# A change to a kernel

A Trainium2 kernel in Tile. Each change is traced through the code before it is run; then its result is given, and at the end why.

## The inputs

From the reference program:

~~~python
D_MODEL = 1024
BATCH = 1
SEQ = 2048
DEPTH = 1
CHUNK = 64
D_MLSTM = D_MODEL // 2
D_POOL = D_MODEL - D_MLSTM
N_HEADS = 4
HEAD_DIM = D_MLSTM // N_HEADS
CONV_WIDTH = 4
POOL_WINDOWS = (2, 4, 8, 16)
N_POOL_GROUPS = len(POOL_WINDOWS)
POOL_GROUP_DIM = D_POOL // N_POOL_GROUPS
N_EXPERT_GROUPS = 4
EXPERTS_PER_GROUP = 8
N_EXPERTS = N_EXPERT_GROUPS * EXPERTS_PER_GROUP
TOP_K = 2
D_EXPERT = D_MODEL // 2
MOE_BLOCK = 128
EPS = 1e-6
COL_U = 0
COL_V = COL_U + D_MLSTM
COL_O = COL_V + D_MLSTM
COL_I = COL_O + D_MLSTM
COL_F = COL_I + N_HEADS
COL_P = COL_F + N_HEADS
IN_COLS = COL_P + D_POOL
kernel_name = "hybrid_mlstm_pool_hmoe_block"
_drawn_inputs = setup_inputs
def setup_inputs(seed: int = 0) -> dict:
    key = jax.random.key(seed)
    ks = jax.random.split(key, 28)
    L = DEPTH
    def nrm(k, shape, scale):
        return jax.random.normal(k, shape, jnp.float32) * scale
    return {
        'x': nrm(ks[0], (BATCH, SEQ, D_MODEL), 1.0),
        'c': nrm(ks[1], (BATCH, D_MODEL), 1.0),
        'ada_w': nrm(ks[2], (L, D_MODEL, 6 * D_MODEL), D_MODEL ** -0.5),
        'ada_b': nrm(ks[3], (L, 6 * D_MODEL), 0.02),
        'norm1_g': 1.0 + nrm(ks[4], (L, D_MODEL), 0.02),
        'w_in': nrm(ks[5], (L, D_MODEL, IN_COLS), D_MODEL ** -0.5),
        'conv_w': nrm(ks[6], (L, CONV_WIDTH, D_MLSTM), CONV_WIDTH ** -0.5),
        'conv_b': nrm(ks[7], (L, D_MLSTM), 0.02),
        'w_q': nrm(ks[8], (L, N_HEADS, HEAD_DIM, HEAD_DIM), HEAD_DIM ** -0.5),
        'w_k': nrm(ks[9], (L, N_HEADS, HEAD_DIM, HEAD_DIM), HEAD_DIM ** -0.5),
        'b_igate': nrm(ks[10], (L, N_HEADS), 0.1),
        'b_fgate': jnp.linspace(3.0, 6.0, N_HEADS, dtype=jnp.float32)[None, :] + nrm(ks[11], (L, N_HEADS), 0.1),
        'mlstm_norm_g': 1.0 + nrm(ks[12], (L, D_MLSTM), 0.02),
        'mlstm_skip': 1.0 + nrm(ks[13], (L, D_MLSTM), 0.1),
        'w_pool': nrm(ks[14], (L, N_POOL_GROUPS, POOL_GROUP_DIM, POOL_GROUP_DIM), POOL_GROUP_DIM ** -0.5),
        'b_pool': nrm(ks[15], (L, D_POOL), 0.02),
        'pool_scale': 1.0 + nrm(ks[16], (L, D_POOL), 0.1),
        'w_out': nrm(ks[17], (L, D_MODEL, D_MODEL), D_MODEL ** -0.5),
        'norm2_g': 1.0 + nrm(ks[18], (L, D_MODEL), 0.02),
        'w_router_group': nrm(ks[19], (L, D_MODEL, N_EXPERT_GROUPS), D_MODEL ** -0.5),
        'b_router_group': nrm(ks[20], (L, N_EXPERT_GROUPS), 0.01),
        'w_router_expert': nrm(ks[21], (L, D_MODEL, N_EXPERTS), D_MODEL ** -0.5),
        'b_router_expert': nrm(ks[22], (L, N_EXPERTS), 0.01),
        'w_expert_gate': nrm(ks[23], (L, N_EXPERTS, D_MODEL, D_EXPERT), D_MODEL ** -0.5),
        'w_expert_up': nrm(ks[24], (L, N_EXPERTS, D_MODEL, D_EXPERT), D_MODEL ** -0.5),
        'w_expert_down': nrm(ks[25], (L, N_EXPERTS, D_EXPERT, D_MODEL), D_EXPERT ** -0.5),
        'final_g': 1.0 + nrm(ks[26], (D_MODEL,), 0.02),
    }
def setup_inputs(seed=0):
    import zlib
    import numpy as np
    out = dict(_drawn_inputs(seed))
    spreads = {}
    factors = {'b_igate': 200.0,
     'mlstm_norm_g': 3.791,
     'b_pool': 3.513,
     'b_router_group': 14.089,
     'b_router_expert': 15.047,
     'final_g': 21.64,
     'norm2_g': 2.682}
    for name, (base, spread) in spreads.items():
        noise = np.random.default_rng([zlib.crc32(name.encode()), seed]).standard_normal(out[name].shape)
        drawn = base * np.exp(spread * noise) if base else spread * noise
        out[name] = jnp.asarray(drawn.astype(out[name].dtype))
    for name, factor in factors.items():
        out[name] = (out[name] * factor).astype(out[name].dtype)
    return out
~~~

## The kernel

This version passes the check below. Parts that the changes do not touch are left out, as marked.

~~~python
from contextlib import ExitStack
import concourse.bass as bass
import concourse.tile as tile
from concourse import mybir
from concourse.bass import ds
from concourse._compat import with_exitstack
F32 = mybir.dt.float32
F32R = mybir.dt.float32r
BF16 = mybir.dt.bfloat16
I32 = mybir.dt.int32
AF = mybir.ActivationFunctionType
OP = mybir.AluOpType
AX = mybir.AxisListType
PSUM = bass.MemoryType.PSUM
DRAM = bass.MemoryType.DRAM
P = 128
T = 2048
D = 1024
DM = 512
NH = 4
DH = 128
EPS = 1e-6
NE = 32
NGR = 4
EPG = 8
DE = 512
KT = D // P
CH = 512
NT = CH // P
NC = T // CH
CAP = T
FAR = 1.0e38
COL_U, COL_V, COL_O, COL_I, COL_P = 0, 512, 1024, 1536, 1544
WINDOWS = (2, 4, 8, 16)
# ... lines 35 to 41 stand in the diff
    return bass.AP(tensor=ap.tensor, offset=ap.offset, ap=[[0, parts], [1, n]])
@with_exitstack
def body(ctx, tc, x, c, ada_w, ada_b, norm1_g, w_in, conv_w, conv_b, w_q, w_k, b_igate, b_fgate,
         mlstm_norm_g, mlstm_skip, w_pool, b_pool, pool_scale, w_out, norm2_g, w_rg, b_rg, w_re, b_re,
         w_eg, w_eu, w_ed, final_g, out):
    nc = tc.nc
    V, S, G, PE, SP = nc.vector, nc.scalar, nc.gpsimd, nc.tensor, nc.sync
    x2 = x.rearrange("b s d -> (b s) d")
    o2 = out.rearrange("b s d -> (b s) d")
    dram = ctx.enter_context(tc.tile_pool(name="dram", bufs=1, space=DRAM))
    acc = dram.tile([T, D], F32, name="acc")
    h2d = dram.tile([T, D], F32, name="h2d")
    table = dram.tile([NE * CAP, 2], F32, name="table")
    const = ctx.enter_context(tc.tile_pool(name="const", bufs=1))
    ident = const.tile([P, P], F32, name="ident")
    V.memset(ident, 1.0)
    G.affine_select(ident, ident, pattern=[[-1, P]], compare_op=OP.is_equal, fill=0.0, base=0, channel_multiplier=1)
# ... lines 59 to 62 left out
    G.iota(base_e, pattern=[[CAP, NE]], base=0, channel_multiplier=0, allow_small_or_imprecise_dtypes=True)
    carry = const.tile([P, NE], F32, name="carry")
    V.memset(carry, 0.0)
    slots = const.tile([P, NB, 2, NE], F32, name="slots")
# ... lines 67 to 72 left out
    rank_at = [0] * NE
    for at, n, first_rank, step in ((slice(0, 2), 2, NE - 1, -1), (slice(2, NE, 2), NE // 2 - 1, NE // 2 - 1, 1),
                                    (slice(NE - 1, NE), 1, 0, 1), (slice(3, NE - 1, 4), NE // 4 - 1, 1, 1),
                                    (slice(5, NE, 4), NE // 4 - 1, NE // 2 - 2, -1)):
        rank_at[at] = [first_rank + step * i for i in range(n)]
        for b in range(NB):
            G.iota(place[:, b, at], pattern=[[step, n]], base=first_rank, channel_multiplier=0,
                   allow_small_or_imprecise_dtypes=True)
    def full_at(q):
# ... lines 82 to 89 stand in the diff
        tok = slots[:, b, 0, cols]
        pin(V.tensor_scalar(gix[b][:, cols], tok, float(T - 1), None, op0=OP.min))
        pin(V.tensor_copy(six[b][:, cols], tok))
    hx = ctx.enter_context(tc.tile_pool(name="hx", bufs=1))
    sel = const.tile([P, 2, NE], F32, name="sel")
# ... lines 95 to 99 left out
    cnt_p = const.tile([1, NE], I32, name="cnt_p")
# ... lines 101 to 105 left out
    def rsqrt(pool, v, shape, name, pin=lambda i: i):
# ... lines 107 to 109 left out
        for _ in range(3):
            pin(V.scalar_tensor_tensor(t, v, -0.5, y, op0=OP.mult, op1=OP.mult))
            pin(V.tensor_tensor(t, t, y, op=OP.mult))
            pin(V.scalar_tensor_tensor(y, t, 1.5, y, op0=OP.add, op1=OP.mult))
        return y
    def split(hi, lo, src, lo_eng=None):
        i = S.activation(hi, src, AF.Copy)
        j = (lo_eng or V).tensor_tensor(lo, src, hi.bitcast(F32), op=OP.subtract)
# ... lines 118 to 124 stand in the diff
            return self.pools[self.of_tag.get(tag, 2)].tile(shape, dtype, name=name, tag=tag, bufs=bufs)
    class Banks:
        pool = None
        def tile(self, shape, dtype, name, tag=None, bufs=1):
            return self.pool.tile(shape, dtype, name=name, tag=tag or name, bufs=bufs) if self.pool else big(shape)
    wb, ps = Tiles(), Banks()
# ... lines 131 to 133 left out
    raws, units, xgs, loads, gathers, scats = {}, {}, {}, [], [], []
    def load(e):
        if e >= NE:
            return
        q = nc.values_load((ids if e > 1 else first_ids)[0:1, e:e + 1], engines=(mybir.EngineType.SP,), min_val=0,
                           max_val=NE - 1)
        eg, eu = (a[ds(q, 1)].rearrange("a p j n -> (a p) j n") for a in (egw, euw))
        ed = edw[ds(q, 1)].rearrange("a p s n -> (a p) s n")
        for m, src in enumerate((eg, eu)):
            for h in range(2):
                raw = hx.tile([P, 4, 512], F32, name="eraw", tag="h", bufs=4)
                loads.append(SP.dma_start(raw, src[:, h * 4:h * 4 + 4, :]))
                raws[e, m, 2 * h], raws[e, m, 2 * h + 1] = raw[:, 0:2, :], raw[:, 2:4, :]
                yield
        for q in range(4):
            raw = hx.tile([P, 1, D], F32, name="eraw", tag="whi" if q < 2 else "wlo", bufs=2)
# ... lines 150 to 156 stand in the diff
        if e >= NE:
# ... lines 158 to 170 stand in the diff
        if e >= NE:
            return
        xg = xgs[e, 1] if b == 2 else hx.tile([P, D], F32, name="xg", tag=f"wraw{b}") if e or b else \
            wb.tile([P, D], F32, name="xg", tag="elo03")
        r = T if e or b else T - CH
        at = bass.IndirectOffsetOnAxis(ap=at_of(gix, gix_0, e, b)[0:n], axis=0)
        gathers.append(keep(G.indirect_dma_start(out=xg[0:n], out_offset=None, in_=h2d[0:r, :], bounds_check=r - 1,
                                                 oob_is_err=False, in_offset=at)))
        xgs[e, b] = xg
    def gather_further(e):
        if e < NE and full_at(e):
            gather(e, 1)
        elif e < NE and half_at(e):
            gather(e, 1, SR)
    def x_t(e, b):
        xg = xgs[e, b]
        n = "" if b == 0 else "i"
        xh = wb.tile([P, KT, P], F32R, name="xh" + n, bufs=1)
        xl = wb.tile([P, KT, P], F32R, name="xl" + n, bufs=1)
        for q in range(2):
            p_ = ps.tile([P, 4, P], F32, name="pxt", tag="pxt", bufs=2)
            for j in range(4):
                PE.transpose(p_[:, j, :], xg[:, q * 4 + j::KT], ident)
            s = slice(q * 4, q * 4 + 4)
            keep(S.activation(xh[:, s, :], p_, AF.Copy))
            keep(V.tensor_tensor(xl[:, s, :], p_, xh[:, s, :].bitcast(F32), op=OP.subtract))
        return xh, xl
    def mm3(out_, ah, al, bh, bl, first, last):
# ... lines 199 to 226 stand in the diff
        def turn(self, h):
            p_ = ps.tile([P, 2, P], F32, name="pat", bufs=1)
            for j in range(2):
                PE.transpose(p_[:, j, :], self.a[:, (2 * h + j) * P:(2 * h + j + 1) * P], ident)
            s = slice(2 * h, 2 * h + 2)
            keep(S.activation(self.ah[:, s, :], p_, AF.Copy))
            keep(V.tensor_tensor(self.al[:, s, :], p_, self.ah[:, s, :].bitcast(F32), op=OP.subtract))
        def down(self, k, hf):
            if hf not in self.py:
                self.py[hf] = ps.tile([P, 512], F32, name=f"py{hf}", bufs=1)
            hi, lo = units[self.e, 2, k]
            cs = slice(hf * 512, hf * 512 + 512)
# ... lines 239 to 245 stand in the diff
        def add(self):
            at = bass.IndirectOffsetOnAxis(ap=at_of(six, six_0, self.e, self.b), axis=0)
            with ExitStack() as order:
                if not (self.e or self.b):
                    order.enter_context(tc.issue_after(scats[-1].ins))
                keep(G.indirect_dma_start(out=acc[:, :], in_=self.y, in_offset=None, bounds_check=T - 1,
                                          oob_is_err=False, out_offset=at, compute_op=OP.add))
    class Half:
        def __init__(self, e, b, at, within):
            self.e, self.b, self.at, self.within = e, b, at, within
            self.xs = wb.tile([P, KT, P], F32R, name="xs", tag="xhi", bufs=1)
            self.y = wb.tile([SR, D], F32, name="ys", tag="xli", bufs=1)
            self.a = self.y[:, 512:1024]
            self.pus, self.py, self.as_ = {}, {}, None
        def turn_x(self, i):
            p_ = ps.tile([P, 4, SR], F32, name="pxs", tag="pxt", bufs=2)
            for j in range(4):
                PE.transpose(p_[:, j, :], xgs[self.e, self.b][0:SR, i * 4 + j::KT], ident[0:SR, 0:SR])
            s = slice(i * 4, i * 4 + 4)
            keep(S.activation(self.xs[:, s, 0:SR], p_, AF.Copy))
            keep(V.tensor_tensor(self.xs[:, s, SR:P], p_, self.xs[:, s, 0:SR].bitcast(F32), op=OP.subtract))
        def mm2(self, out_, a, bh, bl, first, last):
            PE.matmul(out_, a, bh, start=first, stop=False)
            PE.matmul(out_, a, bl, start=False, stop=last)
        def added(self, out_, p_):
            keep(S.activation(out_, p_[SR:P, :], AF.Copy))
            keep(V.tensor_tensor(out_, p_[0:SR, :], out_, op=OP.add))
        def gate(self):
            self.pg = ps.tile([P, DE], F32, name="pgs", tag="py0", bufs=1)
            for k in range(KT):
                hi, lo = units[self.e, 0, k // 2]
                self.mm2(self.pg, self.xs[:, k, :], hi[:, k % 2, :], lo[:, k % 2, :], k == 0, k == KT - 1)
        def silu(self):
            for h in range(2):
                cs = slice(h * 256, h * 256 + 256)
                self.added(self.a[:, cs], self.pg[:, cs])
            for h in range(2):
                cs = slice(h * 256, h * 256 + 256)
                keep(S.activation(self.a[:, cs], self.a[:, cs], AF.Silu))
        def up(self, h, k0=0, k1=KT):
            if k0 == 0:
                self.pus[h] = ps.tile([P, 256], F32, name="pu", bufs=2)
            cs = slice(h * 256, h * 256 + 256)
            for k in range(k0, k1):
                hi, lo = units[self.e, 1, k // 2]
                self.mm2(self.pus[h], self.xs[:, k, :], hi[:, k % 2, cs], lo[:, k % 2, cs], k == 0, k == KT - 1)
        def gated(self, h):
            cs = slice(h * 256, h * 256 + 256)
            t_ = self.y[:, cs]
            self.added(t_, self.pus[h])
            keep(V.tensor_tensor(self.a[:, cs], self.a[:, cs], t_, op=OP.mult))
        def turn(self, h):
            if self.as_ is None:
                self.as_ = wb.tile([P, 4, P], F32R, name="ahl", tag="ah", bufs=1) if self.within else \
                    hx.tile([P, 4, P], F32R, name="ahl", tag="wraw1")
            p_ = ps.tile([P, 2, SR], F32, name="pas", tag="pat", bufs=1)
            for j in range(2):
                PE.transpose(p_[:, j, :], self.a[:, (2 * h + j) * P:(2 * h + j + 1) * P], ident[0:SR, 0:SR])
            s = slice(2 * h, 2 * h + 2)
            keep(S.activation(self.as_[:, s, 0:SR], p_, AF.Copy))
            keep(V.tensor_tensor(self.as_[:, s, SR:P], p_, self.as_[:, s, 0:SR].bitcast(F32), op=OP.subtract))
        def down(self, k, hf):
            if hf not in self.py:
                self.py[hf] = ps.tile([P, 512], F32, name="pys", tag=f"py{hf}", bufs=1)
            hi, lo = units[self.e, 2, k]
            cs = slice(hf * 512, hf * 512 + 512)
            self.mm2(self.py[hf], self.as_[:, k, :], hi[:, 0, cs], lo[:, 0, cs], k == 0, k == 3)
        def weigh(self, hf):
            cs = slice(hf * 512, hf * 512 + 512)
            self.added(self.y[:, cs], self.py[hf])
            keep(V.scalar_tensor_tensor(self.y[:, cs], self.y[:, cs], gts[self.b][0:SR, self.e:self.e + 1],
                                        gate_f[0:SR, cs], op0=OP.mult, op1=OP.mult))
        def add(self):
            keep(G.indirect_dma_start(out=acc[:, :], in_=self.y, in_offset=None, bounds_check=T - 1, oob_is_err=False,
                                      out_offset=bass.IndirectOffsetOnAxis(ap=self.at[0:SR, self.e:self.e + 1], axis=0),
                                      compute_op=OP.add))
# ... lines 322 to 327 stand in the diff
        A.gated(0)
        after("up0")
        A.up(1, 0, KT // 2)
        A.turn(0)
        A.up(1, KT // 2, KT)
        A.gated(1)
        after("up1")
        for hf in range(2):
            A.down(0, hf)
        A.turn(1)
        after("turn")
        for hf in range(2):
            A.down(1, hf)
        after("down")
        for k in (2, 3):
            for hf in range(2):
                A.down(k, hf)
        for hf in range(2):
            A.weigh(hf)
        if e < NE - 1:
            A.add()
        return A.y
    def half_core(e, b, after=lambda m: None):
        H = Half(e, b, six[b], True)
        for i in range(2):
            H.turn_x(i)
        H.gate()
        after("silu")
        H.silu()
        H.up(0)
        H.gated(0)
        after("up0")
        H.up(1, 0, KT // 2)
        H.turn(0)
        H.up(1, KT // 2, KT)
        H.gated(1)
        after("up1")
        H.down(0, 0)
        H.down(1, 0)
        H.turn(1)
        H.down(0, 1)
        H.down(1, 1)
        after("turn")
        for hf in range(2):
            for k in (2, 3):
                H.down(k, hf)
            H.weigh(hf)
        after("down")
        if e < NE - 1:
            H.add()
# ... lines 378 to 384 stand in the diff
        after("gate")
        A.gate(KT // 2, KT)
        A.silu()
        H.gate()
        after("silu")
        A.up(0)
        A.gated(0)
        H.silu()
        A.up(1, 0, KT // 2)
        A.turn(0)
        A.up(1, KT // 2, KT)
        A.gated(1)
        after("up0")
        H.up(0, 0, KT // 2)
# ... lines 399 to 407 stand in the diff
        A.weigh(0)
        after("turn")
        for k in range(2):
            A.down(k, 1)
        H.turn(1)
        for k in (2, 3):
            A.down(k, 1)
        A.weigh(1)
        A.add()
        after("down")
        for hf in range(2):
            for k in range(4):
                H.down(k, hf)
            H.weigh(hf)
        H.add()
    lst = const.tile([1, 2 * NE + 1], I32, name="llist")
    def late_blocks(lp):
        nb = lp.tile([1, NE], F32, name="lnb")
        inc = lp.tile([1, NE], F32, name="linc")
        one = lp.tile([1, NE], F32, name="lone")
        jj = lp.tile([1, NE], F32, name="ljj")
# ... lines 429 to 435 stand in the diff
                if half_at(q) == half_at(r[0]) and full_at(q) == full_at(r[0]) and (len(r) == 1 or q - r[-1] == r[1] - r[0]):
                    r.append(q)
                    break
            else:
                runs.append([q])
# ... lines 441 to 445 left out
        for b in range(1, CAP // P):
            for r, at in runs if b < NB else [(None, slice(0, NE))]:
                if r and b == 1 and full_at(r[0]):
                    continue
                least = P + SR if r and b == 1 and half_at(r[0]) else b * P
                keep(V.scalar_tensor_tensor(nb[:, at], cnts[0:1, at], float(least), nb[:, at], op0=OP.is_gt, op1=OP.add))
                yield
        keep(V.tensor_tensor_scan(inc, one, nb, 0.0, op0=OP.mult, op1=OP.add))
        yield
        end, before = slice(NE - 1, NE), slice(NE - 2, NE - 1)
        keep(V.tensor_scalar(ej[:, 0:1], inc[:, end], 0.0, None, op0=OP.is_gt))
        yield
        for b in range(NB):
            keep(V.scalar_tensor_tensor(nb[:, end], cnts[0:1, end], float(b * P), nb[:, end], op0=OP.is_gt, op1=OP.add))
            yield
        keep(V.scalar_tensor_tensor(inc[:, end], nb[:, end], ej[:, 0:1], inc[:, before], op0=OP.mult, op1=OP.add))
        yield
        keep(V.tensor_scalar(jj, base_e[0:1, :], 1.0 / CAP, None, op0=OP.mult))
# ... lines 464 to 466 left out
        keep(V.tensor_reduce(ej, le, axis=AX.X, op=OP.add))
# ... lines 468 to 472 left out
        for r, at in runs:
# ... lines 474 to 477 left out
        keep(V.tensor_tensor(nb, nb, one, op=OP.add))
# ... lines 479 to 488 left out
        keep(V.tensor_reduce(jj, le, axis=AX.X, op=OP.add))
        yield
        keep(V.tensor_tensor(bj, bj, jj, op=OP.subtract))
# ... lines 492 to 499 left out
    lt = actx_l.enter_context(tc.tile_pool(name="lt", bufs=2, side="right"))
    small = actx_l.enter_context(tc.tile_pool(name="small", bufs=2, side="right"))
    psa = actx_l.enter_context(tc.tile_pool(name="ps", bufs=4, space=PSUM))
# ... lines 503 to 507 left out
    with ExitStack() as actx:
        wl = actx.enter_context(tc.tile_pool(name="wl", bufs=1, side="right"))
        actx_e = ctx.enter_context(ExitStack())
        wk = actx_e.enter_context(tc.tile_pool(name="wk", bufs=2))
        ca = actx_e.enter_context(tc.tile_pool(name="ca", bufs=1))
        def x1_tile(name, t):
            return (lt if t % NT > 1 else wl).tile([P, D], F32, name=name, tag="x1", bufs=2)
# ... lines 515 to 624 left out
        raw_q, unit_q, again = [], [], []
# ... lines 626 to 640 left out
        def prepare():
            raw, left = raw_q.pop(0)
            if -8 <= left < -4:
                hi = wb.tile(list(raw.shape), F32R, name="whi", tag=f"ehi1{left + 8}")
                lo = wb.tile(list(raw.shape), F32R, name="wlo", tag=f"elo1{left + 8}")
            else:
                hi = hx.tile(list(raw.shape), F32R, name="whi", tag="whi", bufs=2)
                lo = hx.tile(list(raw.shape), F32R, name="wlo", tag="wlo", bufs=2)
# ... lines 649 to 677 left out
        def in_v(ch, vh, ifc):
            w = 264 if vh == 0 else 256
            pb = [big([P, w]) for _ in range(NT)]
            for kh in range(2):
                hi, lo = next_unit()
# ... lines 683 to 693 left out
        def in_w(evac):
            pb = [big([P, CH]) for _ in range(2)]
            for kh in range(2):
                hi, lo = next_unit()
# ... lines 698 to 714 left out
        def out_w(ch, hf, tiles, ss, need_y, kept):
            cs = slice(hf * 512, hf * 512 + 512)
# ... lines 717 to 719 left out
            for n, kk in enumerate((2, 3, 0, 1)):
                if n == 2:
                    need_y()
                hi, lo = kept.pop(0) if kept else next_unit()
# ... lines 724 to 741 left out
            for t in tiles:
# ... lines 743 to 747 left out
                    x1s[ch, t] = x1_tile("x1", t)
                x1 = x1s[ch, t]
# ... lines 750 to 770 left out
            def parts(j, hf):
                hh, hl = hhs[j // HK][:, j % HK, :], hls[j // HK][:, j % HK, :]
                if ch:
                    V.tensor_copy(hh, hf)
                    V.tensor_tensor(hl, hf, hh.bitcast(F32), op=OP.subtract)
                else:
                    b = B1[:, j:j + 1]
                    first(V.tensor_scalar(hh, hf, b, None, op0=OP.add))
                    first(V.scalar_tensor_tensor(hl, hf, b, hh.bitcast(F32), op0=OP.add, op1=OP.subtract))
# ... lines 780 to 1168 left out
            e0 = small.tile([P, 2], F32, name="e0", bufs=1)
# ... lines 1170 to 1234 left out
        def rank():
            t_ = lt.tile([NE, 4 + NB, NE], F32, name="key", tag="t2k", bufs=2)
# ... lines 1237 to 1301 left out
        for _ in range(KT):
            next(a1)
        for _ in range(3):
            next(b1)
        for _ in a1:
            pass
        for _ in range(KT):
            next(h0)
        for _ in range(KT - 3):
# ... lines 1311 to 1317 left out
        for _ in b1:
            pass
        for _ in range(HK):
            next(h0)
        ahead(2)
        for _ in h0:
# ... lines 1324 to 1326 left out
        for w in (w_q, w_k):
            t_ = lt.tile([P, NH, DH], F32, name="wqk", tag="t2k", bufs=2)
# ... lines 1329 to 1332 left out
        for w in wqk:
# ... lines 1334 to 1336 left out
            t_ = wk.tile([P, NH, P], F32, name="wqkt", tag="t2k2", bufs=2)
# ... lines 1338 to 1354 left out
        first(V.tensor_tensor(bps, bp, pscl, op=OP.mult))
# ... lines 1356 to 1365 left out
        G.affine_select(pen, pen, pattern=[[1, P]], compare_op=OP.is_ge, fill=1.0e30, base=0, channel_multiplier=-1)
        upper = lt.tile([P, P], BF16, name="upper", bufs=1)
        V.memset(upper, 1.0)
        G.affine_select(upper, upper, pattern=[[1, P]], compare_op=OP.is_gt, fill=0.0, base=0, channel_multiplier=-1)
# ... lines 1370 to 1374 left out
        G.iota(i128, pattern=[[1, P]], base=0, channel_multiplier=0, allow_small_or_imprecise_dtypes=True)
        i32m = i128[:, 0:NE]
        iott = lt.tile([P, T // P], F32, name="iott", bufs=1)
        G.iota(iott, pattern=[[P, T // P]], base=0, channel_multiplier=1, allow_small_or_imprecise_dtypes=True)
# ... lines 1379 to 1390 left out
        for ch in range(NC):
# ... lines 1392 to 1435 left out
            def need_y():
# ... lines 1437 to 1442 left out
                if ch == NC - 1:
                    actx_e.close()
                    wb.pools[0] = mctx.enter_context(tc.tile_pool(name="w0", reuse_waits="tile", bufs=1))
# ... lines 1446 to 1457 left out
            if ch == NC - 1:
                for _ in first_load:
                    pass
                for m in range(2):
                    split_w(0, m)
                for _ in range(4):
                    next(second_load)
# ... lines 1465 to 1468 left out
        gather(0, 1)
        with tc.issue_after(gathers[-1].ins):
            for _ in last_scatter[0]:
                pass
        fetch_slots()
    with mctx:
        wb.pools[1] = mctx.enter_context(tc.tile_pool(name="w1", reuse_waits="tile", bufs=1))
        x0 = x_t(0, 0)
        split_w(0, 2)
        for _ in second_load:
            pass
        with tc.issue_after(last_logits[0].ins):
            core(0, 0, x0)
        actx_l.close()
        cm = wb.pools[2] = mctx.enter_context(tc.tile_pool(name="cm", reuse_waits="tile", bufs=1, side="right"))
        ps.pool = mctx.enter_context(tc.tile_pool(name="psm", reuse_waits="tile", bufs=2, space=PSUM))
        late = late_blocks(cm)
        dyn = slice(1, NE)
        def turn_slots():
            tb = of_order["tb"]
            tp = ps.tile([P, 2, NB * NE], F32, name="ptb", tag="pat", bufs=1)
# ... lines 1490 to 1493 left out
            tp = of_order["tp"].rearrange("p v (b e) -> p b v e", b=NB)
            keep(V.tensor_copy(slots[:, :, :, dyn], tp[:, :, :, dyn]))
            indices(0, dyn, keep)
        six_h = cm.tile([P, NE], I32, name="six_h")
# ... lines 1498 to 1504 stand in the diff
        def fetch_rows(t_):
            r = len(rows_) * P
            SP.dma_start(t_, acc[r:r + P, :])
            rows_.append(t_)
        def squares(xs, name="ssf"):
            ss = cm.tile([P, len(xs)], F32, name=name, bufs=2)
            for i, x_ in enumerate(xs):
                jf = hx.tile([P, D], BF16, name="jf", tag="wraw0")
# ... lines 1513 to 1527 left out
        def norm_rows(*tiles, eng=V):
            for j in tiles:
                scaled(rows_[j], roots_of[j // 4 * 4], j % 4, eng)
                SP.dma_start(o2[j * P:(j + 1) * P, :], rows_[j])
# ... lines 1532 to 1539 stand in the diff
            keep(G.indirect_dma_start(out=x_, out_offset=None, in_=acc[:, :], bounds_check=T - 1, oob_is_err=False,
                                      in_offset=bass.IndirectOffsetOnAxis(ap=gix[b][:, q:q + 1], axis=0)))
        def add_again(b):
            keep(V.tensor_tensor(again[b], again[b], last_y[b], op=OP.add))
        def store_again(b):
            q = NE - 1
            return keep(G.indirect_dma_start(out=o2, out_offset=bass.IndirectOffsetOnAxis(ap=six[b][:, q:q + 1], axis=0),
# ... lines 1547 to 1559 stand in the diff
                        fetch_rows(hx.tile([P, D], F32, name="xf", tag=tag, bufs=2))
                for i in range(2):
                    room_again(i)
                    fetch_again(i)
            elif (b, m) == (0, "down"):
                norm_squares(0)
            elif (b, m) == (0, "end"):
                norm_roots(0)
# ... lines 1568 to 1573 stand in the diff
                norm_rows(5, eng=G)
                norm_rows(4)
            elif (b, m) == (1, "up1"):
                norm_rows(6)
                norm_rows(7, eng=G)
            elif (b, m) == (1, "turn"):
                add_again(0)
                norm_squares(12)
            elif (b, m) == (1, "down"):
# ... lines 1583 to 1619 stand in the diff
                    gather(1, 0)
                elif e == 0 and m == "up0":
                    place_further()
                if e == NE - 4 and m == "silu":
                    for _ in late:
# ... lines 1625 to 1690 stand in the diff
        fetch_again(2)
        lds, (cnt,) = nc.values_load_multi_w_load_instructions(cnt_p[0:1, NE - 1:NE], min_val=0, max_val=CAP,
                                                               bass_reorder=False)
        for i in lds:
            if i.ins.engine != mybir.EngineType.SP:
                keep(i)
        firsts = []
        def rest(m):
            if m == "silu":
                again[3] = squares([again[i] for i in range(2)], "ssa")
                norm_roots(12)
                norm_rows(8, 10)
                norm_rows(13, 15, eng=G)
            elif m == "up0":
                again[3] = roots(again[3], 2, "rsa")
            elif m == "up1":
                norm_rows(12)
            elif m == "turn":
                norm_rows(14)
                for i in range(2):
                    scaled(again[i], again[3], i, (V, G)[i])
            elif m == "down":
                stored = [store_again(b) for b in range(2)]
                tc.declare_no_dep(stored[1].ins, stored[0].ins, reason="an expert has a token once")
                firsts.extend(stored)
        with tc.If(cnt > 2 * P) as much:
            with tc.If(cnt > 2 * P + SR) as more:
                y = core(NE - 1, 2, x_t(NE - 1, 2), rest)
                keep(V.tensor_tensor(again[2], again[2], y, op=OP.add))
            with more.Else():
                y = half_core(NE - 1, 2, rest)
                keep(V.tensor_tensor(again[2][0:SR], again[2][0:SR], y, op=OP.add))
            scaled(again[2], roots(squares([again[2]], "ssc"), 1, "rsc"), 0)
# ... lines 1724 to 1729 left out
        for _ in late:
            pass
    n_late = nc.values_load(lst[0:1, 2 * NE:2 * NE + 1], min_val=0, max_val=NE)
    with tc.If(n_late > 0):
        with ExitStack() as lctx:
            lb = lctx.enter_context(tc.tile_pool(name="lb", bufs=1))
            lw = lctx.enter_context(tc.tile_pool(name="lw", bufs=2))
            ps = lctx.enter_context(tc.tile_pool(name="psl", bufs=1, space=PSUM))
# ... lines 1738 to 1743 left out
            with tc.For_i(0, n_late, 1) as j:
                qv = nc.values_load(lst[0:1, ds(j, 1)], engines=(mybir.EngineType.SP,), min_val=0, max_val=NE - 1)
                ev = nc.values_load(ids[0:1, ds(qv, 1)], engines=(mybir.EngineType.SP,), min_val=0, max_val=NE - 1)
                bv = nc.values_load(lst[0:1, ds(j + NE, 1)], engines=(mybir.EngineType.SP,), min_val=0,
                                    max_val=CAP // P - 1)
# ... lines 1749 to 1759 left out
                xh = lb.tile([P, KT, P], F32R, name="lxh")
                xl = lb.tile([P, KT, P], F32R, name="lxl")
# ... lines 1762 to 1768 left out
                def part(src, k, n):
                    raw = lw.tile([P, 1, 512], F32, name="lraw")
                    SP.dma_start(raw, src[ds(ev, 1), :, k * 512:(k + 1) * 512].rearrange("a p n -> p a n"))
                    hi = lw.tile([P, 512], F32R, name="lhi")
                    lo = lw.tile([P, 512], F32R, name="llo")
# ... lines 1774 to 1776 left out
                for m, src in enumerate((wgr, wur)):
                    for k in range(KT):
                        hi, lo = part(src, k, 512)
# ... lines 1780 to 1788 left out
                ah = lb.tile([P, 4, P], F32R, name="lah")
                al = lb.tile([P, 4, P], F32R, name="lal")
# ... lines 1791 to 1793 left out
                for hf in range(2):
                    cs = slice(hf * 512, hf * 512 + 512)
                    py = ps.tile([P, 512], F32, name="lpy")
                    for k in range(4):
                        hi, lo = part(wdr, 2 * k + hf, 512)
# ... lines 1799 to 1805 left out
        with ExitStack() as fctx:
            fp = fctx.enter_context(tc.tile_pool(name="fp", reuse_waits="tile", bufs=3))
# ... lines 1808 to 1811 left out
                xt_ = fp.tile([P, n, D], F32, name="xf", bufs=4)
# ... lines 1813 to 1827 left out
def kernel(**inputs):
# ... lines 1829 to 1835 left out
    for name in _INS:
        a = _np.ascontiguousarray(inputs[name])
        arrays[f"in_{name}_dram"] = a
        args.append(nc.dram_tensor(f"in_{name}_dram", a.shape, _mybir.dt.from_np(a.dtype), kind="ExternalInput").ap())
    for i, (shape, dtype) in enumerate(_OUTS):
        dt = _mybir.dt.from_np(_np.dtype(dtype))
        args.append(nc.dram_tensor(f"out_{i}_dram", shape, dt, kind="ExternalOutput").ap())
# ... lines 1843 to 1846 left out
~~~

## The check

Each version is built for the chip and then run in the instruction-level simulator with its race detector on. The run must end, and the outputs must be finite and agree with the reference within bounds. A version can fail by a data race, a semaphore race, a deadlock, NaN or inf, wrong values, a read of memory that it has not written, or a refusal by the build. The simulator fills memory that was never written with NaN and refuses most reads of bytes that still belong to an earlier tile. Tile gives a tile its slot at its first write; tiles of one tag take their slots in the order in which the code first writes them, while other ready work may be reordered; a deadlock over slots is found when the kernel is built.

## Change 1, to the kernel above

~~~diff
--- before.py
+++ after.py
@@ -35,7 +35,7 @@
 HALO = 15
 NB = 3
 SR = P // 2
-N_FULL, N_HALF, OPEN_HALF, OPEN_NONE = 4, 9, 6, 16
+N_FULL, N_HALF = 4, 9
 def bc(ap, shape):
     return ap.to_broadcast(shape)
 def row_ap(ap, n, parts=P):
@@ -82,8 +82,6 @@
         return q == 0 or rank_at[q] < N_FULL
     def half_at(q):
         return N_FULL <= rank_at[q] < N_FULL + N_HALF
-    def open_at(q):
-        return q != NE - 1 and (rank_at[q] < OPEN_HALF or N_FULL + N_HALF <= rank_at[q] < OPEN_NONE or q == 0)
     ecol = const.tile([P, 1], F32, name="ecol")
     G.iota(ecol, pattern=[[0, 1]], base=0, channel_multiplier=1, allow_small_or_imprecise_dtypes=True)
     def indices(b, cols, pin=lambda i: i):
@@ -118,7 +116,7 @@
         return i, j
     class Tiles:
         pools = {}
-        of_tag = {f"{a}{b}": 0 for a in ("ehi", "elo") for b in ("00_0", "01_0", "02", "03", "10", "11", "12", "13")}
+        of_tag = {f"{a}{m}{q}": 0 for a in ("ehi", "elo") for m in range(2) for q in range(4)}
         of_tag.update({t: 1 for t in ("xh", "xl", "act", "ah", "al", *(f"{a}2{q}" for a in ("ehi", "elo") for q in range(4)))})
         def tile(self, shape, dtype, name, tag=None, bufs=1):
             tag = tag or name
@@ -150,7 +148,7 @@
             loads.append(SP.dma_start(raw, ed[:, q:q + 1, :]))
             raws[e, 2, q] = raw
             yield
-    on_pool = {False: ((1, 1), (2, 1), (2, 3)), True: ((0, 1), (0, 3), (1, 1), (1, 3), (2, 1), (2, 3))}
+    on_pool = ((0, 1), (0, 3), (1, 1), (1, 3), (2, 1), (2, 3))
     def keep(i):
         return tc.keep_in_program_order(i) if ps.pool else i
     def split_w(e, m, qs=range(4)):
@@ -158,13 +156,21 @@
             return
         n, w = (2, 512) if m < 2 else (1, 1024)
         for q in qs:
-            n_ = f"{m}{q}_{e % 2}" if m == 0 and q < 2 else f"{m}{q}"
-            hi = wb.tile([P, n, w], F32R, name="ehi", tag="ehi" + n_)
-            lo = wb.tile([P, n, w], F32R, name="elo", tag="elo" + n_)
-            i, j = split(hi, lo, raws[e, m, q], G if (m, q) in on_pool[e == 0] else V)
+            hi = wb.tile([P, n, w], F32R, name="ehi", tag=f"ehi{m}{q}")
+            lo = wb.tile([P, n, w], F32R, name="elo", tag=f"elo{m}{q}")
+            i, j = split(hi, lo, raws[e, m, q], G if e == 0 and (m, q) in on_pool else V)
             keep(i)
             keep(j)
             units[e, m, q] = hi, lo
+    def coming(e0):
+        further = (part for e in range(e0 + 1, NE) for part in load(e))
+        for e in range(e0, NE):
+            for m in range(3):
+                for q in range(4):
+                    split_w(e, m, (q,))
+                    if m == 2 or q % 2:
+                        next(further, None)
+                    yield
     def at_of(tiles, tile_0, e, b):
         return tiles[b][:, e:e + 1] if e or b else tile_0
     def gather(e, b, n=P):
@@ -199,28 +205,36 @@
         PE.matmul(out_, ah, bh, start=first, stop=False)
         PE.matmul(out_, ah, bl, start=False, stop=False)
         PE.matmul(out_, al, bh, start=False, stop=last)
+    def mm_all(out_, xh, xl, parts, k0, k1):
+        for k in range(k0, k1):
+            hi = parts(k)[0]
+            PE.matmul(out_, xh[:, k, :], hi, start=k == 0, stop=False)
+            PE.matmul(out_, xl[:, k, :], hi, start=False, stop=False)
+        for k in range(k0, k1):
+            PE.matmul(out_, xh[:, k, :], parts(k)[1], start=False, stop=k == KT - 1)
     class Block:
-        def __init__(self, e, b, x):
-            self.e, self.b, (self.xh, self.xl) = e, b, x
-            self.pg = ps.tile([P, DE], F32, name="pg", bufs=1)
-            self.a = wb.tile([P, DE], F32, name="act", bufs=1)
-            self.ah = wb.tile([P, 4, P], F32R, name="ah", bufs=1)
-            self.al = wb.tile([P, 4, P], F32R, name="al", bufs=1)
+        def __init__(self, e, b, x, beside=False):
+            self.e, self.b, self.x = e, b, x
+            self.n = "i" if beside else ""
+            self.pg = None
+            self.a = wb.tile([P, DE], F32, name="act", tag="act" + self.n)
+            self.ah = wb.tile([P, 4, P], F32R, name="ah", tag="ah" + self.n)
+            self.al = wb.tile([P, 4, P], F32R, name="al", tag="al" + self.n)
             self.pus, self.py, self.y = {}, {}, None
+        def turn_x(self, i):
+            if i == 0:
+                self.x = x_t(self.e, self.b)
         def gate(self, k0=0, k1=KT):
-            for k in range(k0, k1):
-                hi, lo = units[self.e, 0, k // 2]
-                mm3(self.pg, self.xh[:, k, :], self.xl[:, k, :], hi[:, k % 2, :], lo[:, k % 2, :], k == 0, k == KT - 1)
+            if k0 == 0:
+                self.pg = ps.tile([P, DE], F32, name="pg", tag="py0" if self.n else "pg", bufs=1)
+            mm_all(self.pg, *self.x, lambda k: [t_[:, k % 2, :] for t_ in units[self.e, 0, k // 2]], k0, k1)
         def silu(self):
             keep(S.activation(self.a, self.pg, AF.Silu))
         def up(self, h, k0=0, k1=KT):
             if k0 == 0:
                 self.pus[h] = ps.tile([P, 256], F32, name="pu", bufs=2)
             cs = slice(h * 256, h * 256 + 256)
-            for k in range(k0, k1):
-                hi, lo = units[self.e, 1, k // 2]
-                mm3(self.pus[h], self.xh[:, k, :], self.xl[:, k, :], hi[:, k % 2, cs], lo[:, k % 2, cs], k == 0,
-                    k == KT - 1)
+            mm_all(self.pus[h], *self.x, lambda k: [t_[:, k % 2, cs] for t_ in units[self.e, 1, k // 2]], k0, k1)
         def gated(self, h):
             cs = slice(h * 256, h * 256 + 256)
             keep(V.tensor_tensor(self.a[:, cs], self.a[:, cs], self.pus[h], op=OP.mult))
@@ -239,7 +253,7 @@
             mm3(self.py[hf], self.ah[:, k, :], self.al[:, k, :], hi[:, 0, cs], lo[:, 0, cs], k == 0, k == 3)
         def weigh(self, hf):
             if self.y is None:
-                self.y = wb.tile([P, D], F32, name="y", tag="y" if self.e or self.b else "xh")
+                self.y = wb.tile([P, D], F32, name="y", tag="y" + self.n if self.e or self.b else "xh")
             cs = slice(hf * 512, hf * 512 + 512)
             keep(V.scalar_tensor_tensor(self.y[:, cs], self.py[hf], at_of(gts, slot_0[:, 1:2], self.e, self.b),
                                         gate_f[:, cs], op0=OP.mult, op1=OP.mult))
@@ -322,6 +336,7 @@
     def core(e, b, x, after=lambda m: None):
         A = Block(e, b, x)
         A.gate()
+        after("gate")
         A.silu()
         after("silu")
         A.up(0)
@@ -378,7 +393,7 @@
         return H.y
     def joint_core(e, x, after):
         A = Block(e, 0, x)
-        H = Half(e, 1, six_h, False)
+        H = Block(e, 1, None, True) if full_at(e) else Half(e, 1, six_h, False)
         A.gate(0, KT // 2)
         for i in range(2):
             H.turn_x(i)
@@ -399,9 +414,10 @@
         A.turn(1)
         H.up(0, KT // 2, KT)
         H.gated(0)
+        after("up1")
         H.up(1)
         H.gated(1)
-        after("up1")
+        after("up")
         for k in range(4):
             A.down(k, 0)
         H.turn(0)
@@ -429,7 +445,7 @@
         le = lp.tile([1, NE, NE], F32, name="lle")
         ej = lp.tile([1, NE], F32, name="lej")
         keep = tc.keep_in_program_order
-        shut = [q for q in range(NE - 1) if not open_at(q)]
+        shut = list(range(NE - 1))
         runs = []
         for q in shut:
             for r in runs:
@@ -1498,7 +1514,7 @@
         def place_further():
             for b in range(1, NB):
                 indices(b, dyn, keep)
-            lim = wb.tile([P, NE], F32, name="lim", tag="ehi01_1")
+            lim = wb.tile([P, NE], F32, name="lim")
             keep(V.tensor_scalar(lim[:, dyn], cnts[:, dyn], float(P + SR), 2.0 * T, op0=OP.is_gt, op1=OP.mult))
             keep(V.tensor_tensor(six_h[:, dyn], lim[:, dyn], slots[:, 1, 0, dyn], op=OP.add))
         fg, rows_ = [], []
@@ -1532,8 +1548,7 @@
         sums_of, roots_of = {}, {}
         again, last_y = {}, []
         def room_again(b):
-            tag, n = (("xh", 1), ("xl", 1), ("ehi00_0", 1))[b]
-            again[b] = wb.tile([P, D], F32, name="xa", tag=tag, bufs=n)
+            again[b] = wb.tile([P, D], F32, name="xa", tag=("xh", "xl", "ehi01")[b])
         def fetch_again(b):
             q = NE - 1
             x_ = again[b]
@@ -1547,13 +1562,12 @@
                                              in_=again[b], in_offset=None, bounds_check=T - 1, oob_is_err=False))
         def last_hook(b, m):
             if (b, m) == (0, "silu"):
-                for q in range(2):
-                    for part in ("ehi", "elo"):
-                        fetch_rows(wb.tile([P, D], F32, name="xf", tag=f"{part}0{q}_0"))
                 for _ in range(4):
                     t_ = hx.tile([P, 2, D], F32, name="xf", tag="h", bufs=4)
                     for i in range(2):
                         fetch_rows(t_[:, i, :])
+                for tag in ("yi", "xf"):
+                    fetch_rows(wb.tile([P, D], F32, name="xf", tag=tag))
             elif (b, m) == (0, "up1"):
                 for tag in ("whi", "wlo"):
                     for _ in range(2):
@@ -1568,6 +1582,8 @@
                 norm_rows(0, 1, 2, 3)
                 norm_squares(4)
             elif (b, m) == (1, "silu"):
+                for part in ("ehi", "elo"):
+                    fetch_rows(wb.tile([P, D], F32, name="xf", tag=part + "00"))
                 norm_squares(8)
             elif (b, m) == (1, "up0"):
                 norm_roots(4)
@@ -1583,37 +1599,34 @@
                 norm_roots(8)
                 norm_rows(9, 11, eng=G)
         x1 = [x_t(0, 1)]
-        gather(0, 2)
+        feed = coming(1)
+        def take(n):
+            for _ in range(n):
+                next(feed, None)
         for e in range(NE):
-            if e:
-                split_w(e, 0, (2, 3))
-                if not open_at(e):
-                    gather_further(e + 1)
-                if not half_at(e):
-                    split_w(e, 1, (1, 0, 2, 3))
-            for _ in load(e + 1) if e else ():
-                pass
             nxt = []
-            def own(m, e=e):
+            last = e == NE - 1
+            def between(m, e=e, nxt=nxt, last=last):
                 if m == "gate":
-                    split_w(e, 1, (1, 0, 2, 3))
+                    take(2 if e else 0)
+                elif last:
+                    pass
                 elif m == "silu":
-                    split_w(e, 2, (0, 1))
+                    take(2)
                 elif m == "up0":
-                    split_w(e, 2, (3, 2) if half_at(e) else (2,))
-                elif m == "up1" and not half_at(e):
-                    split_w(e, 2, (3,))
-            def following(m, e=e, nxt=nxt):
-                if m == "up1":
-                    split_w(e + 1, 0, (0,))
+                    take(2 if full_at(e) or half_at(e) else 1)
+                elif m == "up1" and not (e and (full_at(e) or half_at(e))):
+                    take(2)
+                elif m == "up":
+                    take(1)
                 elif m == "turn":
-                    if e + 1 < NE:
-                        nxt.append(x_t(e + 1, 0))
+                    take(1)
+                    nxt.append(x_t(e + 1, 0))
                     gather(e + 2, 0)
                     for _ in range(2 if e else 0):
                         next(late, None)
                 elif m == "down":
-                    split_w(e + 1, 0, (1,))
+                    take(2)
                 if e == 0 and m == "silu":
                     turn_slots()
                     place_slots()
@@ -1625,66 +1638,28 @@
                         pass
                     fg.append(cm.tile([P, D], F32, name="fg", tag="lle"))
                     SP.dma_start(fg[0], row_ap(final_g, D))
-                if e == NE - 1:
-                    last_hook(1, m)
-            def both(m, own=own, following=following):
-                own(m)
-                following(m)
+            if e:
+                take(2)
+                gather_further(e + 1)
             if e == 0:
-                core(0, 1, x1[0], following)
-            elif full_at(e):
+                core(0, 1, x1[0], between)
+                gather_further(1)
+            elif last:
                 x1 = []
-                def first_then(m, own=own, e=e, x1=x1):
-                    own(m)
+                def first_then(m, e=e, x1=x1, between=between):
+                    between(m)
                     if m == "turn":
                         x1.append(x_t(e, 1))
-                    if m == "down":
+                    elif m == "down":
                         gather(e, 2)
-                    if e == NE - 1:
-                        last_hook(0, m)
+                    last_hook(0, m)
                 last_y[:] = [core(e, 0, x0, first_then)]
-                if e == NE - 1:
-                    last_hook(0, "end")
-                last_y.append(core(e, 1, x1[0], following))
-            elif half_at(e):
-                joint_core(e, x0, both)
+                last_hook(0, "end")
+                last_y.append(core(e, 1, x1[0], lambda m: last_hook(1, m)))
+            elif full_at(e) or half_at(e):
+                joint_core(e, x0, between)
             else:
-                core(e, 0, x0, both)
-            if open_at(e):
-                with ExitStack() as after_loads:
-                    after_loads.enter_context(tc.issue_after(loads[-1].ins))
-                    lds, (cnt,) = nc.values_load_multi_w_load_instructions(
-                        cnt_p[0:1, e:e + 1], min_val=0, max_val=CAP, bass_reorder=False)
-                for i in lds:
-                    if i.ins.engine != mybir.EngineType.SP:
-                        keep(i)
-                def third(e=e):
-                    if not full_at(e):
-                        gather(e, 2)
-                    with tc.If(cnt > 2 * P + SR) as more:
-                        core(e, 2, x_t(e, 2))
-                    with more.Else():
-                        half_core(e, 2)
-                def second_and_third(e=e):
-                    core(e, 1, x_t(e, 1))
-                    with tc.If(cnt > 2 * P):
-                        third()
-                if full_at(e):
-                    with tc.If(cnt > 2 * P):
-                        third()
-                elif half_at(e):
-                    with tc.If(cnt > P + SR):
-                        gather(e, 1)
-                        second_and_third()
-                else:
-                    with tc.If(cnt > P):
-                        gather(e, 1)
-                        with tc.If(cnt > P + SR) as more:
-                            second_and_third()
-                        with more.Else():
-                            half_core(e, 1)
-            if open_at(e):
-                gather_further(e + 1)
+                core(e, 0, x0, between)
             x0 = nxt[0] if nxt else None
         add_again(1)
         room_again(2)
~~~

### Trace

1. Hunks in order.
   - Constants and `open_at` go.
   - `of_tag`: pool 0 holds `ehi{m}{q}`/`elo{m}{q}` for m 0..1, q 0..3. The `_0`/`_1` pairs for m=0, q<2 go.
   - `split_w`: one slot per unit tag. `coming` streams splits and loads.
   - `mm_all` reorders matmuls. `Block` gains a beside form with tags `acti`, `ahi`, `ali`, `yi`, and `pg` on bank tag `py0`.
   - `core` gains a "gate" hook, `joint_core` an "up" hook and a `Block` for full experts.
   - `shut` covers 0..30. `lim` gets its own tag.
   - `room_again` uses `xh`, `xl`, `ehi01`.
   - Row fetches move to `yi`, `xf`, and later `ehi00`, `elo00`.
   - The main loop is rebuilt on `take`, and the inline `tc.If` third blocks go.

2. Ranks. `rank_at[0], [1]` = 31, 30. Evens 2..30 get 15..29. Indices 3,7,..,27 get 1..7; 5,9,..,29 get 14 down to 8; 31 gets 0. Full experts: 0, 3, 7, 11, 31. Half: 13, 15, 17, 19, 21, 23, 25, 27, 29. Every joint expert is odd.

3. Does `coming` keep splits and loads aligned? `load` yields 8 times per expert. `coming` calls `next(further)` at odd q for m 0,1 (4) and at each q of m=2 (4), also 8. A raw `h` slot is reloaded only after both its halves are split: m=0 q=1 precedes the load. Aligned.

4. Do the takes reach each unit before use? Expert 0: 2+2+2+1+2 = 9. Expert 1: start 2 gives 11, "gate" gives 13, then 2, 1, 2, 1, 2 to 21. A joint expert takes 2+2+2+2+1+1+2 = 12 as well. Before expert 31: 9+12·30 = 369 of 372; its start gives 371 and "gate" reaches 372, so (31,2,3) exists before any down. Supplied in time.

5. One slot per tag: in `joint_core`, "gate" splits its second unit as (e+1,0,0), though `H.gate()` has yet to read (e,0,0). Does that lock? The kept S write to `ehi00` waits for `H.gate`. That needs H's x, evacuated by `turn_x` before the hook, and bank `py0`, freed earlier. `A.silu` behind the split is not needed by `H.gate`, which writes another bank. PE goes ahead; this costs only waiting.

6. At "up0" the take splits (e+1,0,3) and (e+1,1,0), while `H.up(0)` and `H.up(1)` still read (e,1,0). `pu` has 2 slots; H's pair needs `A.gated(0)` and `A.gated(1)`, both emitted before the hook. `A.turn(1)` needs `pat`, evacuated in `A.turn(0)`, also before. No cycle.

7. At "down" the take reaches (e+1,2,0) while `H.down(0, hf)` remains. `H.down(0,1)` needs `py1`, freed by `A.weigh(1)`, and operands from `H.turn(0)`, both earlier. `H.weigh(0)` may queue behind the split, but `H.down(0,1)` does not need it. Open.

8. Gathers: `gather_further(e + 1)` now precedes expert e's blocks. Could `wraw1` be replaced before `xgs[e, 1]` is read? Joint experts are odd, so when e is odd, e+1 is even and the call does nothing; at e = 30 it gathers for 31, after 29 is finished. Safe.

9. Banks: `pg` 1, `pu` 2, `pxt` 2, `pat` 1, `py0` 1, `py1` 1 make 8, the bank count per partition that the Trainium skill's PSUM page gives. `mm_all` starts only at the first k=0 matmul, and the group owns its bank. Pool cm drops four 4 KiB tags and gains about 14 KiB, so it shrinks.

10. Late blocks: experts 0..30 now all have overflow counted; full ones skip b=1, half ones use 192, and `lim` pushes `six_h` out of range when the block will be done late. `runs` now includes a lone [9]; lines 441 to 445, which build its slice, are left out.

11. Row fetches for expert 31. (0,"silu"): 8 rows in `h`, then `yi` and `xf`, so 10. (0,"up1"): 4 more, so 14. (1,"silu"): `ehi00` and `elo00`, rows 14 and 15. `norm_squares(12)` at (1,"turn") comes after them. The row count agrees.

12. Who holds `ehi00` and `elo00` then? `split_w(31, 0, ...)` put `units[31, 0, 0]` there, with one slot each. `core(31,1)` has finished its gate at "silu". Is that the last reader? After the loop, `y = core(NE - 1, 2, x_t(NE - 1, 2), rest)` inside `tc.If(cnt > 2 * P + SR)` calls `A.gate()`, which reads `units[31, 0, 0..3]`; `half_core(NE - 1, 2, rest)` reads the same. So it is not.

13. Before the change, expert 31 used `ehi00_1`/`ehi01_1` (31 % 2 = 1), and rows and `again[2]` used the `_0` tags, whose last unit readers were expert 30's. The change merges the two.

14. Follow the slot. The new `xf` tile in `ehi00` gets its slot only at release of `units[31,0,0]`, and the release depends on all accessors, including the gate matmuls inside the If. Those come after `norm_squares(12)`, which reads row 14 in the preceding hook. `rest` inside the If itself normalises rows 14 and 15 and uses `norm_roots(12)`. An If body is scheduled as one unit, so it needs the row fetch first, while the fetch needs the If's gate to be done.

15. The same at `room_again(2)`: `again[2]` takes tag `ehi01`, held by `units[31, 0, 1]`. `fetch_again(2)` writes it before the If, and the If body both reads `units[31,0,1]` and adds `y` into `again[2]`. A second cycle. Could the old bytes be read stale instead? Only if the slot were given before release, and slots come from released tiles.

16. By contrast `again[0]` and `again[1]` in `xh` and `xl` are harmless: `x_t(31, 2)` uses `xhi`/`xli`.

17. Weighing: both cycles are independent of data, so the slot can never be given. The first met is the row fetch into `ehi00`. Possible trouble in unseen lines (the lone run, other users of old tag names) ranks below. The forecast is a slot deadlock, expected to be reported when the kernel is built.

Verdict before the run: it deadlocks (chance of passing: 4 in 100).

### Result

The version deadlocked.

~~~text
DeadlockException: Deadlock detected!
Tile xa_17320 (needed by I-17323, InstDMACopy from kernel.py::1555) is waiting for a slot of tag 'ehi01' of pool 'w0' (bufs=1); all of that tag's slots are held by ehi_16770.
Tile xf_17163 (needed by I-17164, InstDMACopy from kernel.py::1523) is waiting for a slot of tag 'ehi00' of pool 'w0' (bufs=1); all of that tag's slots are held by ehi_16765.
Tile xf_17165 (needed by I-17166, InstDMACopy from kernel.py::1523) is waiting for a slot of tag 'elo00' of pool 'w0' (bufs=1); all of that tag's slots are held by elo_16766.
If the tiles on a line above must be live at the same time, raise bufs= for their tag or give some of them another tag.
  line 1818, in kernel: with _tile.TileContext(nc) as tc:
~~~

## Trying a fix

Steps 12 to 15 found it: `xf_17163`, `xf_17165` and `xa_17320` wait for `ehi00`, `elo00` and `ehi01`, held by expert 31's units until the `If`. The three rows need slots freed earlier; tag `h` has two after `norm_rows(0, 1, 2, 3)`, at no added space.

~~~diff
--- before.py
+++ after.py
@@ -1549,5 +1549,6 @@
         again, last_y = {}, []
         def room_again(b):
-            again[b] = wb.tile([P, D], F32, name="xa", tag=("xh", "xl", "ehi01")[b])
+            again[b] = wb.tile([P, D], F32, name="xa", tag=("xh", "xl")[b]) if b < 2 else \
+                hx.tile([P, D], F32, name="xa", tag="h", bufs=4)
         def fetch_again(b):
             q = NE - 1
@@ -1583,6 +1584,7 @@
                 norm_squares(4)
             elif (b, m) == (1, "silu"):
-                for part in ("ehi", "elo"):
-                    fetch_rows(wb.tile([P, D], F32, name="xf", tag=part + "00"))
+                t_ = hx.tile([P, 2, D], F32, name="xf", tag="h", bufs=4)
+                for i in range(2):
+                    fetch_rows(t_[:, i, :])
                 norm_squares(8)
             elif (b, m) == (1, "up0"):
~~~

Rows 0 to 3 are normalised and stored at `(0, "end")`, before either new tile is written, so two of the four `h` slots come free: one for rows 14 and 15, one for `again[2]`. All expert loads are over, and `units[31, 0, *]` stays intact for the third block. No tag grows. What remains is a left-out user of `h` or of rows 0 to 3, or a fault that the deadlock hid; neither seems likely. Chance of passing: 84 in 100.

The patched version passed the check.

The pass shows that tag `h` can take what the three tiles held, now in two tiles, and that the deadlock hid no second fault that the check finds; the patched version was not run on a chip. The patch cures the fault and keeps the change. It gives up the unit slots as room for these tiles, which now wait for the last use of earlier tiles in `h`. No run tested either edit alone.

## Why change 1 failed

A tile gets a slot only after the last use of the tile that holds it. The `If` is scheduled as one unit, so a fetch that it needs cannot wait for a read inside it. Before the change, expert 31's first two gate units stood in the `_1` tags, while rows and `again[2]` used the `_0` tags, last read as units by expert 30.

On a chip. The build stops while the instructions are being ordered, so no program exists and nothing reaches a chip.

The trace in hindsight. Steps 12 to 15 decided it, and the run of the patched version bears them out: with the row fetches and `again[2]` in `h`, nothing else stops the schedule.

Step 10 is false: "`runs` now includes a lone [9]". With `shut` 0 to 30, expert 8 opens a run and 9 and 10 join it: [8, 9, 10]. The runs are [0, 3], [1, 2], [4, 5, 6], [7, 11], [8, 9, 10], the evens 12 to 30 and the odds 13 to 29; none is single.

Step 14's claim that `norm_squares(12)` reads row 14 rests on left-out lines, but `norm_rows(14)` inside the `If` suffices. Step 17's "first met" is not settled, since the waits are reported together. The doubts closed in steps 5 to 7 did not return in the passing run.

To carry over. When a tile takes a tag whose slots are all held, as after a merge of alternating tags, list every later reader of the tile that it replaces, including readers inside a conditional after the loop, and see that none of them must wait for the new tile. A conditional waits as a whole for all that it needs.
